# A change to a kernel

A Trainium2 kernel in raw Bass. Each change is traced through the code before it is run; then its result is given, and at the end why.

## The inputs

From the reference program:

~~~python
D_MODEL = 1024
BATCH = 1
SEQ = 128
DEPTH = 2
DEC_BATCH = 1
DEC_SEQ = 256
PAST_LEN = 128
GRID_W = 64
D_MIX = D_MODEL
ATT_WIDTH = D_MIX // 4
SSD_WIDTH = 3 * D_MIX // 8
RWKV_WIDTH = D_MIX - ATT_WIDTH - SSD_WIDTH
SSD_HEAD_DIM = 64
SSD_HEADS = SSD_WIDTH // SSD_HEAD_DIM
SSD_GROUPS = 2
SSD_STATE = 64
SSD_CONV = 5
SSD_CHUNK = 128
SSD_CONV_DIM = SSD_WIDTH + 2 * SSD_GROUPS * SSD_STATE
RWKV_HEAD_DIM = 64
RWKV_HEADS = RWKV_WIDTH // RWKV_HEAD_DIM
DECAY_LORA = 64
AAA_LORA = 64
GATE_LORA = 128
RWKV_GN_EPS = 64e-5
ATT_V_DIM = 64
ATT_HEADS = ATT_WIDTH // ATT_V_DIM
ATT_QK_DIM = ATT_V_DIM // 2
ATT_Q_BLOCK = 128
ROPE_BASE = 10000.0
N_GROUPS = 4
EXPERTS_PER_GROUP = 4
N_EXPERTS = N_GROUPS * EXPERTS_PER_GROUP
EXPERT_HIDDEN = D_MODEL // 4
NORM_EPS = 1e-6
N_IN = sum(IN_WIDTHS)
IN_SPLITS = tuple(sum(IN_WIDTHS[:i + 1]) for i in range(len(IN_WIDTHS) - 1))
kernel_name = 'hybrid_ssd_rwkv7_diffattn_hmoe_prefix_dit_step'
F32 = jnp.float32
~~~

The reference program's inputs, by name, type and shape:

~~~text
x_prompt: float32 [1, 128, 1024]
x_sample: float32 [1, 256, 1024]
c: float32 [1, 1024]
cache_attn_k: float32 [1, 2, 128, 4, 2, 32]
cache_attn_v: float32 [1, 2, 128, 4, 64]
state_ssd: float32 [1, 2, 2, 6, 64, 64]
state_rwkv: float32 [1, 2, 2, 6, 64, 64]
c_ctx: float32 [1024]
ada_w: float32 [2, 1024, 6144]
ada_b: float32 [2, 6144]
norm1_g: float32 [2, 1024]
norm2_g: float32 [2, 1024]
w_in: float32 [2, 1024, 3212]
ssd_conv_w: float32 [2, 5, 640]
ssd_conv_b: float32 [2, 640]
ssd_dt_bias: float32 [2, 2, 6]
ssd_a_log: float32 [2, 2, 6]
ssd_d: float32 [2, 6]
ssd_norm_g: float32 [2, 384]
rwkv_w0: float32 [2, 2, 384]
rwkv_w2: float32 [2, 2, 64, 384]
rwkv_a0: float32 [2, 2, 384]
rwkv_a2: float32 [2, 2, 64, 384]
rwkv_g2: float32 [2, 128, 384]
rwkv_kk: float32 [2, 384]
rwkv_ka: float32 [2, 384]
rwkv_rk: float32 [2, 6, 64]
rwkv_ln_g: float32 [2, 384]
rwkv_ln_b: float32 [2, 384]
att_qnorm_g: float32 [2, 32]
att_knorm_g: float32 [2, 32]
att_lambda: float32 [2, 4, 32]
att_onorm_g: float32 [2, 64]
w_out: float32 [2, 1024, 1024]
moe_wg: float32 [2, 1024, 4]
moe_bg: float32 [2, 4]
moe_we: float32 [2, 1024, 16]
moe_be: float32 [2, 16]
moe_w1: float32 [2, 16, 1024, 256]
moe_w3: float32 [2, 16, 1024, 256]
moe_w2: float32 [2, 16, 256, 1024]
~~~

## The kernel

This version passes the check below. Parts that the changes do not touch are left out, as marked.

~~~python
import math
from contextlib import ExitStack
import numpy as np
import concourse.bass as bass
from concourse import mybir
F32 = mybir.dt.float32
BF16 = mybir.dt.bfloat16
F32R = mybir.dt.float32r
ACT = mybir.ActivationFunctionType
ALU = mybir.AluOpType
AXX = mybir.AxisListType.X
P = 128
D = 1024
KD = D // P
DEPTH = 2
CTX, LAT = 128, 256
NT = CTX + LAT
TT = NT // P
# ... lines 19 to 22 left out
EXPERTS, HIDDEN = 16, 256
SLOT = KD * 256
RING = 6
# ... lines 26 to 39 left out
ADA_SLOT0 = IN_SLOT0 + N_INS
LORA_SLOT = ADA_SLOT0 + ADA_LATER
# ... lines 42 to 49 stand in the diff
C_COS = C_LVT + 7 * 128
C_SIN = C_COS + LAT
# ... lines 52 to 58 stand in the diff
NA = sum(n for _, n in ROWS_A)
NB = sum(n for _, n in ROWS_B)
# ... lines 61 to 64 left out
    _at += _c
BC = dict(dt_bias=0, a_log=12, d=24, rbias=30, lam=50, lami=178)
# ... lines 67 to 73 stand in the diff
    put(C_ONE, np.ones((P, P)))
    put(C_B32, (i // 32 == j // 32) / 32.0)
# ... lines 76 to 102 left out
    c[:, C_SCAN:C_SCAN + NT] = (np.arange(NT) % P != 0)[None, :]
    c[:, C_IOTA:C_IOTA + 4] = [4, 3, 2, 1]
# ... lines 105 to 110 stand in the diff
    return np.array([[x, 1.0 - x] for x in li], np.float32)
def job_order():
    def ada(q):
        return ([(f"at{q - 1}", "v")] if q > ADA_EARLY else []) + [(f"ar{q}", "a")]
    jobs = [(f"ar{q}", "a") for q in range(ADA_EARLY)]
    jobs += [("sum1", "a"), ("prmA", "v"), ("prmB", "v"), ("sst", "v"), ("rst", "v"), ("kct", "v"), ("ada", "v"), ("dt", "v")]
    for slot in IN_SLOTS:
# ... lines 118 to 157 left out
    jobs += [(f"var{j}", "a") for j in range(NJ)]
    jobs += [(f"bon{j}", "v") for j in range(NJ)]
# ... lines 160 to 167 stand in the diff
        self.n, self.by, self.count, self.before = n, by, count, before
def job_table(order):
    table, counts, listed = {}, {"v": 0, "a": 0}, []
    for n, (name, by) in enumerate(order):
        counts[by] += 1
        table[name] = Job(n, by, counts[by], listed[n - 8] if n >= 8 else None)
# ... lines 174 to 178 left out
def build(nc, A, O, consts_d, lconst_d):
    with ExitStack() as ctx:
        def sb(name, n, dt=F32):
            return ctx.enter_context(nc.sbuf_tensor(name, [P, n], dt))
        twice = [("ring", RING * SLOT), ("h_t", KD * NT), ("y_t", KD * NT), ("rkv", 9 * NT), ("ar_b", 9216), ("ar_a", 7680)]
        with ExitStack() as first:
            ring, h_t, y_t, rkv_f, ar_b, ar_a = [first.enter_context(nc.sbuf_tensor(name, [P, n], F32)) for name, n in twice]
        ring_r, h_r, y_r, rkv_r, ar_br, ar_ar = [ctx.enter_context(nc.sbuf_tensor(name + "_r", [P, n], F32R)) for name, n in twice]
        cst = sb("cst", C_N)
# ... lines 188 to 190 left out
        vtok = sb("vtok", TT * NT)[:, :].rearrange("p (t n) -> p t n", t=TT)
# ... lines 192 to 196 left out
        gs = sb("gs", 32)[:, :].rearrange("p (m s) -> p m s", s=2)
# ... lines 198 to 200 left out
        bktok = sb("bktok", 4 * NT)[:, :].rearrange("p (d w n) -> p d w n", d=2, w=2)
        xwa = bktok[:, 1, 0, :]
        srk = sb("srk", 384)[:, :].rearrange("p (d j v) -> p d j v", d=2, j=3)
        sri = sb("sri", 384)[:, :].rearrange("p (d j v) -> p d j v", d=2, j=3)
# ... lines 205 to 211 stand in the diff
        ident, ones = cc(C_ID), cc(C_ONE)
        slot = lambda k: ring[:, (k % RING) * SLOT:(k % RING + 1) * SLOT]
        slot8 = lambda k: slot(k).rearrange("p (c n) -> p c n", c=KD)
        slot2 = lambda k: slot(k).rearrange("p (c n) -> p c n", c=2)
        hv = h_t[:, :].rearrange("p (c t) -> p c t", t=NT)
# ... lines 217 to 242 left out
        rhs_b = h_t[:, 0:768].rearrange("p (g i v) -> p g i v", g=4, i=3)
# ... lines 244 to 250 stand in the diff
        xbcp = ar_b[:, 0:1960].rearrange("p (c t) -> p c t", t=392)
        conv = ar_b[:, 1960:3900].rearrange("p (c t) -> p c t", t=CONVW)
        zz = ar_b[:, 3900:5052].rearrange("p (c t) -> p c t", t=NT)
        tok = ar_b[:, 5052:6588].rearrange("p (t n) -> p t n", t=TT)
# ... lines 255 to 270 stand in the diff
        def in_width(n):
# ... lines 272 to 293 left out
        lg, rg1, rg2, rg3 = s3(0, 20), s3(60, 4), s3(72, 4), s3(84, 16)
        rg4, rg5, rg6 = s3(132, 4), s3(144, 4), s3(156, 4)
        r1, r2, r3, r4, r5 = (s3(168 + 3 * k, 1) for k in range(5))
        gate = s3(190, 16)
        names = ("bank_full emptied_v emptied_a v_chain a_chain par_in bc_in init_in wsmall_in stats_sq mod_ready "
                 "h_part h_ready x_ready conv_raw conv_in conv_done dt_pre dt_sp dt_one cs_pre cs_exp xw_ready s_ready "
# ... lines 300 to 307 stand in the diff
        ring_free = ctx.enter_context(nc.semaphore("ring_free"))
# ... lines 309 to 315 left out
        table, totals = job_table(job_order())
# ... lines 317 to 331 left out
        def _(sp):
# ... lines 333 to 337 left out
            with sp.Fori(0, DEPTH) as l:
# ... lines 339 to 377 left out
                for k in range(PRE_SLOTS):
# ... lines 379 to 383 left out
                    if k < ADA_FIRST or ADA_SLOT0 <= k < LORA_SLOT:
                        n = k if k < ADA_FIRST else k - ADA_SLOT0 + ADA_FIRST
                        sp.dma_start(slot8(k), dl("ada_w").rearrange("a (c p) n -> p (a c) n", p=P)[:, :, 256 * n:256 * n + 256]).then_inc(full, 16)
                    elif k < ADA_SLOT0:
                        parts = IN_SLOTS[k - IN_SLOT0]
                        c0, w = parts[0][1], in_width(k - IN_SLOT0)
                        sp.dma_start(slot8(k)[:, :, 0:w], dl("w_in").rearrange("a (c p) n -> p (a c) n", p=P)[:, :, c0:c0 + w]).then_inc(full, 16)
                    elif k == LORA_SLOT:
# ... lines 392 to 394 left out
                        sp.dma_start(slot(k)[:, 768:1152], dl("rwkv_g2").rearrange("a p n -> p (a n)")).then_inc(full, 16)
# ... lines 396 to 408 stand in the diff
            if k % RING == LORA_SLOT % RING and k >= LORA_SLOT:
                v += EXTRA
            return v
        def lring(l, i):
            return l * (16 * (LAYER_SLOTS // RING) + (EXTRA if i == LORA_SLOT % RING else 0))
        @block.gpsimd
        def _(g):
            def clear(i):
                g.wait_ge(engine_done, i * 3 + 3)
                g.sem_inc(gone_on, 1)
                for s in cleared:
                    g.sem_clear(s)
                g.sem_inc(go_on, 1)
            def mask_step(s):
                for g4 in range(4):
                    up = g4 < 2
# ... lines 425 to 432 stand in the diff
                so = stg[0:64, 0:768].rearrange("p (d i g n) -> p d i g n", d=2, i=3, g=2)
                for d in range(2):
                    for gg in range(2):
                        g.dma_start(O[4][0, bass.ds(l, 1), d, 3 * gg:3 * gg + 3].rearrange("a i p n -> p (a i) n"), so[:, d, :, gg, :]).then_inc(stored, 16)
                g.wait_ge(S["stage_kv"], 1)
                g.dma_start(O[2][0, bass.ds(l, 1)].rearrange("a t h m k -> (a t) (h m k)"), stg[:, 768:1024]).then_inc(stored, 16)
                g.dma_start(O[3][0, bass.ds(l, 1)].rearrange("a t h k -> (a t) (h k)"), vat[:, 0, :]).then_inc(stored, 16)
                g.wait_ge(stored, l * 128 + 96)
                g.sem_inc(S["out_free"], 1)
                for d in range(2):
                    g.wait_ge(S["decay_exp"], 4 * d + 4)
                    g.tensor_tensor(f_rho[d][:, :, :], rkv[:, 0:3, :], en[:, :, :], ALU.mult).then_inc(S["rho_ready"], 1)
# ... lines 445 to 447 left out
                for d in range(2):
# ... lines 449 to 454 stand in the diff
                g.wait_ge(S["tok_done"], 2 * t + 2)
                dst = O[0][0] if t == 0 else O[1][0, 128 * (t - 1):128 * t]
                g.dma_start(dst, xin[:, t, :]).then_inc(stored, 16)
            g.wait_ge(stored, DEPTH * 128 + 48)
        @block.tensor
        def _(pe):
            tb = [pre_table]
            def claim(name):
                job = tb[0][name]
                if job.before is not None:
                    pe.wait_ge(S["emptied_" + job.before.by], job.before.count)
                return bank(job)
            def mm(out, lhsT, rhs, start=True, stop=True):
                return pe.matmul(out, lhsT, rhs, start=start, stop=stop)
            def mm3(out, lhi, llo, rhi, rlo, start, stop):
                pe.matmul(out, lhi, rhi, start=start, stop=False)
                pe.matmul(out, lhi, rlo, start=False, stop=False)
                return pe.matmul(out, llo, rhi, start=False, stop=stop)
            def full(ins):
                ins.then_inc(S["bank_full"], 1)
            def tr(out, in_, n=P):
                return pe.transpose(out, in_, ident[0:n, 0:n])
# ... lines 477 to 489 left out
            with pe.Fori(0, DEPTH) as l:
                def arrived(k):
                    pe.wait_ge(ring_full[k % RING], lring(l, k % RING) + ring_value(k))
                def used(ins):
                    ins.then_inc(ring_free, 1)
# ... lines 495 to 524 left out
                pe.sem_inc(S["passed"], 1)
# ... lines 526 to 530 left out
                pe.sem_inc(S["passed"], 1)
# ... lines 532 to 553 left out
                pe.sem_inc(S["passed"], 1)
# ... lines 555 to 845 left out
                for c in range(KD):
                    pe.wait_ge(S["h2_ready"], c + 1)
                    pe.wait_ge(S["hc2_ready"], c + 1)
                    i = mm(b[0:20, 0:NT], wrt[:, c, :], hv[:, c, :], c == 0, c == KD - 1)
                full(i)
                pe.wait_ge(S["emptied_v"], table["rtr"].count)
                b = claim("rt")
# ... lines 853 to 903 stand in the diff
            for t in range(TT):
# ... lines 905 to 910 left out
        def _(v):
            cnt = counter()
            tb = [pre_table]
            def do(ins, name="v_chain"):
                step(v, cnt, ins, name)
            def filled(name):
                v.wait_ge(S["bank_full"], tb[0][name].n + 1)
                return bank(tb[0][name])
            def tell(name):
                cnt[name] = cnt.get(name, 0) + 1
                v.sem_inc(S[name], 1)
# ... lines 922 to 927 left out
                do(v.tensor_copy(x_t[:, c, :], filled(f"x{c}")[:, 0:NT]), "emptied_v")
# ... lines 929 to 932 left out
            with v.Fori(0, DEPTH) as l:
# ... lines 934 to 936 left out
                do(v.tensor_copy(par[:, 0:NA], b[:, 0:NA]), "emptied_v")
                b = filled("prmB")
                do(v.tensor_copy(par[:, NA:NA + NB], b[:, 0:NB]), "emptied_v")
                b = filled("sst")
                do(v.tensor_copy(bktok[:, 0, 0, :], b[:, 0:384]), "emptied_v")
                b = filled("rst")
                do(v.tensor_copy(sri[:, :, :, :].rearrange("p d j v -> p (d j v)"), b[:, 0:384]), "emptied_v")
                b = filled("kct")
                do(v.tensor_copy(kct[:, :, :].rearrange("p j t -> p (j t)"), b[:, 0:256]), "emptied_v")
# ... lines 946 to 1003 left out
                do(v.tensor_copy(csc[:, :, :, :].rearrange("p w t u -> p (w t u)"), b[:, 0:72]), "emptied_v")
# ... lines 1005 to 1024 left out
                    do(v.tensor_copy(loc[:, t].rearrange("p d i v -> p (d i v)"), b[:, 0:384]), "emptied_v")
# ... lines 1026 to 1105 left out
                    do(v.tensor_copy(o_at[:, j, P * t:P * t + P], b[:, 0:P]), "emptied_v")
# ... lines 1107 to 1178 left out
                        do(v.tensor_copy(rhs_b[:, g4], b[:, 0:192].rearrange("p (i v) -> p i v", i=3)), "emptied_v")
# ... lines 1180 to 1188 left out
                            do(v.tensor_copy(yo, bv), "emptied_v")
# ... lines 1190 to 1199 left out
                            do(v.tensor_copy(sri[:, d], srk[:, d]), "rwkv_st")
# ... lines 1201 to 1227 left out
                v.wait_ge(S["h2_part"], 1)
# ... lines 1229 to 1231 left out
                b = filled("rtr")
                do(v.tensor_copy(lg_rows, b[0:20, 0:NT]), "emptied_v")
# ... lines 1234 to 1247 stand in the diff
                e3 = rg3.rearrange("p t (g e) -> p t g e", g=4)
# ... lines 1249 to 1251 left out
                first_max(rg4, r2, rg5)
# ... lines 1253 to 1258 stand in the diff
                do(TS(r4, r3, 1.0, None, ALU.add))
# ... lines 1260 to 1303 stand in the diff
                meet(v, l + 1)
                cnt.clear()
        @block.scalar
        def _(a):
            cnt = counter()
            tb = [pre_table]
            def do(ins, name="a_chain"):
                step(a, cnt, ins, name)
            def filled(name):
                a.wait_ge(S["bank_full"], tb[0][name].n + 1)
                return bank(tb[0][name])
            def tell(name):
                cnt[name] = cnt.get(name, 0) + 1
                a.sem_inc(S[name], 1)
            def act(out, in_, f, **kw):
                return a.activation(out, in_, f, **kw)
# ... lines 1320 to 1328 left out
            with a.Fori(0, DEPTH) as l:
# ... lines 1330 to 1352 left out
                    a.sem_inc(S["passed"], 1)
                    if n >= 2:
                        a.wait_ge(ring_free, l * LAYER_SLOTS + (RING + k - 1))
                        a.sem_inc(S["passed"], 1)
# ... lines 1357 to 1501 left out
                for s in range(3):
# ... lines 1503 to 1520 left out
                    if s == 0:
                        a.wait_ge(S["out_free"], 1)
# ... lines 1523 to 1526 left out
                for j in range(NJ):
# ... lines 1528 to 1533 stand in the diff
                do(act(rs[:, :], rs[:, :], ACT.Exp, scale=-0.5), "h2_part")
# ... lines 1535 to 1562 stand in the diff
            for t in range(TT):
# ... lines 1564 to 1568 left out
def kernel(**inputs):
# ... lines 1570 to 1575 left out
    for name, value in inputs.items():
        value = _np.ascontiguousarray(value)
        arrays["in_" + name] = value
# ... lines 1579 to 1585 stand in the diff
    r = _run(nc, [arrays], core_ids=[0])
    return tuple(r.results[0][f"out_{i}"] for i in range(len(_OUTS)))
~~~

## The check

Each version is built for the chip and then run in the instruction-level simulator with its race detector on. The run must end, and the outputs must be finite and agree with the reference within bounds. A version can fail by a data race, a semaphore race, a deadlock, NaN or inf, wrong values, a read of memory that it has not written, or a refusal by the build. The simulator fills memory that was never written with NaN and refuses most reads of bytes that still belong to an earlier tile.

## Change 1, to the kernel above

~~~diff
--- before.py
+++ after.py
@@ -42,8 +42,15 @@
 ADA_GROUPS, ADA_EARLY = (ADA_FIRST + ADA_LATER) // 2, ADA_FIRST // 2
 OUT_SLOT = LORA_SLOT + 1
 PRE_SLOTS = OUT_SLOT + 4
-LAYER_SLOTS = PRE_SLOTS + 3 * EXPERTS
-assert PRE_SLOTS % RING == 0 and LAYER_SLOTS % RING == 0 and RING == 6
+PAIRS = 2 * NT
+SPILL = (PAIRS - 1) // P
+BLOCKS = EXPERTS + SPILL
+SORTED = PAIRS + P
+MOE_SEQ = [(b, i) for n in range(BLOCKS + 1) for b, i in ((n, 0), (n, 1), (n - 1, 2)) if 0 <= b < BLOCKS]
+MOE_SLOT = {part: PRE_SLOTS + n for n, part in enumerate(MOE_SEQ)}
+IDLE_SLOTS = -(PRE_SLOTS + len(MOE_SEQ)) % RING
+LAYER_SLOTS = PRE_SLOTS + len(MOE_SEQ) + IDLE_SLOTS
+assert LAYER_SLOTS % RING == 0 and RING == 6
 C_ID, C_ONE, C_B32, C_B64, C_UI, C_LI, C_US, C_LS, C_ROT, C_NF, C_NB = (128 * i for i in range(11))
 C_LV = 128 * 11
 C_LVT = C_LV + 7 * 128
@@ -52,7 +59,9 @@
 C_SCAN = C_SIN + LAT
 C_IOTA = C_SCAN + NT
 C_EPS, C_GN, C_KKB = C_IOTA + 4, C_IOTA + 5, C_IOTA + 6
-C_N = C_IOTA + 8
+C_ROW = C_IOTA + 8
+C_N = C_ROW + PAIRS // P
+C_ALL = C_N + SORTED
 ROWS_A = [("conv_w", 25), ("conv_b", 5), ("ssd_g", 3), ("w0", 6), ("a0", 6), ("kk", 3), ("ka", 3), ("rk", 3),
           ("ln_g", 3), ("ln_b", 3), ("qn", 1), ("kn", 1), ("on", 1)]
 ROWS_B = [("ada_b", 48), ("n1", 8), ("n2", 8)]
@@ -67,7 +76,7 @@
 NBC = 180
 SH1, SC1, G1, SH2, SC2, G2 = (8 * i for i in range(6))
 def shape_constants():
-    c = np.zeros((P, C_N), np.float32)
+    c = np.zeros((P, C_ALL), np.float32)
     i, j = np.arange(P)[:, None], np.arange(P)[None, :]
     put = lambda at, m: c.__setitem__((slice(None), slice(at, at + m.shape[1])), m.astype(np.float32))
     put(C_ID, i == j)
@@ -105,6 +114,8 @@
     c[:, C_EPS] = 1e-6
     c[:, C_GN] = 64e-5
     c[:, C_KKB] = 8 * math.log(2.0)
+    put(C_ROW, i + P * np.arange(PAIRS // P)[None, :])
+    c[:, C_N:] = np.arange(SORTED)[None, :]
     return c
 def layer_constants():
     li = [0.8 - 0.6 * math.exp(-0.3 * l) for l in range(DEPTH)]
@@ -160,8 +171,16 @@
     jobs += [(f"gt{j}", "v") for j in range(NJ)]
     jobs += [(f"out{m}", "v") for m in range(KD)]
     jobs += [("sum2", "a"), ("rtr", "v"), ("rt", "v")]
-    jobs += [(f"gb{e}", "a") for e in range(EXPERTS)]
-    jobs += [(f"ytr{c}", "v") for c in range(KD)]
+    jobs += [(f"ht{t}{hf}", "a") for t in range(TT) for hf in range(2)]
+    jobs += [("rank", "v"), ("gs0", "a"), ("gs1", "a"), ("pb0", "a"), ("pb1", "a")]
+    jobs += [(f"hg{c}{hf}", "av"[hf]) for c in range(KD) for hf in range(2)]
+    for b in range(BLOCKS + 1):
+        if b < BLOCKS:
+            jobs += [(f"up{b}", "v")]
+        if b > 0:
+            jobs += [(f"dn{b - 1}0", "v"), (f"dn{b - 1}1", "v")]
+    jobs += [(f"yt{i}{hf}", "v") for i in range(PAIRS // P) for hf in range(2)]
+    jobs += [(f"un{c}", "v") for c in range(KD)]
     return jobs
 class Job:
     def __init__(self, n, by, count, before):
@@ -205,7 +224,7 @@
         stg = sb("stg", 1024)
         sml = sb("sml", 420)
         rs = sb("rs", NT)
-        zer = sb("zer", 512, BF16)
+        itab = sb("itab", 32, mybir.dt.int32)
         ps = ctx.enter_context(nc.psum_tensor("ps", [P, 8, 512], F32))
         def cc(at, n=128):
             return cst[:, at:at + n]
@@ -244,7 +263,32 @@
         nu_b = h_t[:, 768:1536].rearrange("p (g i v) -> p g i v", g=4, i=3)
         lg_rows = ar_b[0:20, 2304:2688]
         sq2 = ar_b[:, 0:3072].rearrange("p (c t) -> p c t", t=NT)
-        gates = ar_a[:, 0:EXPERTS * NT].rearrange("p (e t) -> p e t", t=NT)
+        iota = vtok.rearrange("p t n -> p (t n)")[:, 0:SORTED]
+        htok_hi = y_r[:, :].rearrange("p (t d) -> p t d", t=TT)
+        htok_lo = rkv_r[:, 0:3072].rearrange("p (t d) -> p t d", t=TT)
+        htok = ar_b[:, 3072:6144].rearrange("p (t d) -> p t d", t=TT)
+        pick = ar_ar[:, 0:2304].rearrange("p (t s) -> p t s", t=TT)
+        gpick = ar_a[:, 2304:6912].rearrange("p (k t s) -> p k t s", k=2, t=TT)
+        hgt = ar_b[:, 0:KD * SORTED].rearrange("p (c s) -> p c s", s=SORTED)
+        gsb = ar_b[:, 7168:7168 + SORTED]
+        sh2 = [ar_b[:, 8064 + 256 * k:8320 + 256 * k] for k in range(2)]
+        hid2 = [ar_b[:, 8576 + 256 * k:8832 + 256 * k].rearrange("p (m s) -> p m s", m=2) for k in range(2)]
+        gm2 = [ar_b[:, 9088:9216], rs[:, 0:128]]
+        stage2 = [h_t[:, 1024 * k:1024 * k + 1024].rearrange("p (c s) -> p c s", c=KD) for k in range(2)]
+        yst = ar_a[:, 0:KD * SORTED].rearrange("p (c s) -> p c s", s=SORTED)
+        place = y_r[:, 0:2304].rearrange("p (i t) -> p i t", t=NT)
+        ys_hi = [ar_br[:, 1024 * i:1024 * i + 1024] for i in range(6)]
+        ys_lo = [ar_br[:, 6144 + 1024 * i:7168 + 1024 * i] for i in range(3)] + [rkv_r[:, 1024 * i:1024 * i + 1024] for i in range(3)]
+        posb = bktok.rearrange("p d w n -> p (d w n)")[:, 0:768].rearrange("p (k t) -> p k t", k=2)
+        rsc = bktok.rearrange("p d w n -> p (d w n)")[:, 768:1536]
+        hot = rsc[:, 0:144].rearrange("p (k t u) -> p k t u", k=3, t=3)
+        where = rsc[:, 144:192].rearrange("p (t u) -> p t u", t=3)
+        spot = rsc[:, 192:288].rearrange("p (k t u) -> p k t u", k=2, t=3)
+        cnt16, inc16, off16, xs16, xi16, xe16, q16, v16 = (rsc[:, 288 + 16 * k:304 + 16 * k] for k in range(8))
+        own, own2 = (rsc[:, 416 + 80 * k:496 + 80 * k].rearrange("p (j u) -> p j u", u=16) for k in range(2))
+        tabf = rsc[:, 576:602]
+        cntb = rsc[:, 608:608 + BLOCKS]
+        pos2 = rsc[:, 640:646].rearrange("p (k t) -> p k t", k=2)
         loc = h_t[:, 0:1152].rearrange("p (t d i v) -> p t d i v", t=3, d=2, i=3)
         sin = h_t[:, 1152:2304].rearrange("p (t d i v) -> p t d i v", t=3, d=2, i=3)
         xwt = h_t[:, 2304:3072].rearrange("p (g d i v) -> p g d i v", g=2, d=2, i=3)
@@ -255,16 +299,7 @@
         qk = ar_b[:, 6588:8124].rearrange("p (c t) -> p c t", t=NT)
         vat = ar_b[:, 8124:8892].rearrange("p (t n) -> p t n", t=TT)
         f_al, f_rho, f_be, f_ka = ([three(ar_b, 4 * d + k) for d in range(2)] for k in range(4))
-        hid_hi = ar_br[:, 0:768].rearrange("p (m t) -> p m t", m=2)
-        hid_lo = ar_br[:, 768:1536].rearrange("p (m t) -> p m t", m=2)
-        sh = ar_b[:, 1536:2304].rearrange("p (m t) -> p m t", m=2)
-        th = ar_b[:, 2304:3072].rearrange("p (m t) -> p m t", m=2)
-        h_hi = ar_br[:, 3072:6144].rearrange("p (c t) -> p c t", t=NT)
-        h_lo = h_r[:, :].rearrange("p (c t) -> p c t", t=NT)
-        w_hi = [[y_r[:, 0:1024], y_r[:, 1024:2048]], [rkv_r[:, 0:1024], rkv_r[:, 1024:2048]],
-                [y_r[:, 2048:3072], rkv_r[:, 2048:3072]]]
         w_lo = lambda k: ring_r[:, (k % RING) * SLOT:(k % RING + 1) * SLOT]
-        ytok = ar_a[:, 0:TT * D].rearrange("p (t d) -> p t d", t=TT)
         hin_hi = ar_ar[:, 0:3072].rearrange("p (c t) -> p c t", t=NT)
         hin_lo = ar_ar[:, 3072:6144].rearrange("p (c t) -> p c t", t=NT)
         w_in_hi = [[ar_ar[:, 6144:7168], y_r[:, 0:1024]], [y_r[:, 1024:2048], y_r[:, 2048:3072]]]
@@ -300,8 +335,8 @@
                  "csr_read ec_ready d_ready e_ready cd_ready g_ready ssd_y yssd_sq stage_ssd stage_rwkv stage_kv "
                  "lam_pre lam_exp qk_sq qk_rs qk_ready sc_max sc_exp w_ready o_ready att_done kk_sq kk_max kk_rs "
                  "lora_ready decay_pre decay_exp f_ready nw_ready x1_ready s0_ready rwkv_y bon_in gn_c gn_rs y_ready "
-                 "x2_ready h2_part h2_ready rt_pre rt_exp gate_ready moe_y moe_tok out_free xin_in rwkv_st zx s_moe "
-                 "t_moe t2_moe hp_moe hi_moe lo_moe hhi_moe hlo_moe hc_ready hc2_ready kx_ready rho_ready hhi_in hlo_in hi_in lo_in mask_in mask_done hid_moe tok_done sn_rs on_rs passed").split()
+                 "x2_ready h2_part h2_ready rt_pre rt_exp gate_ready out_free xin_in rwkv_st zx s_moe "
+                 "hc_ready hc2_ready kx_ready rho_ready hhi_in hlo_in hi_in lo_in mask_in mask_done ht_hi ht_lo hot_ready pos_ready tab_ready pad_zero y_zero iota_in pick_ready gpick_ready hg_v stage_in hid_ready place_ready ys_hi tok_done sn_rs on_rs passed").split()
         S = {n: ctx.enter_context(nc.semaphore(n)) for n in names}
         cleared = [S[n] for n in names if n not in ("par_in", "bc_in", "init_in", "wsmall_in", "xin_in")]
         ring_full = [ctx.enter_context(nc.semaphore(f"ring_full{i}")) for i in range(RING)]
@@ -396,13 +431,20 @@
                     else:
                         m = k - OUT_SLOT
                         sp.dma_start(slot2(k), dl("w_out").rearrange("a (c p) n -> p (a c) n", p=P)[:, 2 * m:2 * m + 2, :]).then_inc(full, 16)
-                with sp.Fori(0, EXPERTS // 2) as j:
-                    for e in range(2):
-                        for i, name in enumerate(("moe_w1", "moe_w3", "moe_w2")):
-                            k = PRE_SLOTS + 3 * e + i
-                            src = A[name].rearrange("l e a b -> (l e) a b")[bass.ds(l * EXPERTS + j * 2 + e, 1)]
-                            sp.wait_ge(ring_free, before + j * 6 + (k + 1))
-                            sp.dma_start(slot8(k) if i < 2 else slot2(k), src.rearrange("a (c p) n -> p (a c) n", p=P)).then_inc(ring_full[k % RING], 16)
+                def expert_part(k, e, i):
+                    src = A[("moe_w1", "moe_w3", "moe_w2")[i]].rearrange("l e a b -> (l e) a b")[bass.ds(l * EXPERTS + e, 1)]
+                    sp.wait_ge(ring_free, before + (k + 1))
+                    sp.dma_start(slot8(k) if i < 2 else slot2(k), src.rearrange("a (c p) n -> p (a c) n", p=P)).then_inc(ring_full[k % RING], 16)
+                spilled = {}
+                for b, i in MOE_SEQ:
+                    if b >= EXPERTS and b not in spilled:
+                        if b == EXPERTS:
+                            sp.wait_ge(S["tab_ready"], 1)
+                        spilled[b] = sp.value_load(itab[0:1, BLOCKS + b - EXPERTS:BLOCKS + b - EXPERTS + 1], min_val=0, max_val=EXPERTS - 1)
+                    expert_part(MOE_SLOT[b, i], b if b < EXPERTS else spilled[b], i)
+                for k in range(LAYER_SLOTS - IDLE_SLOTS, LAYER_SLOTS):
+                    sp.wait_ge(ring_free, before + (k + 1))
+                    sp.sem_inc(ring_full[k % RING], 16)
         EXTRA = 32
         def ring_value(k):
             v = 16 * (k // RING + 1)
@@ -425,8 +467,6 @@
                     for n, (dst, mk) in enumerate(((m_l2, C_US if up else C_LS), (m_m1, C_UI if up else C_LI), (m_m2, C_UI if up else C_LI))):
                         g.wait_ge(S["mask_in"], 12 * s + 3 * g4 + n + 1)
                         g.tensor_tensor(dst[:, g4], dst[:, g4], cc(mk).unsqueeze(1).to_broadcast([P, 3, P]), ALU.mult).then_inc(S["mask_done"], 1)
-            g.memset(zer[:, :], 0.0).then_inc(S["zx"], 1)
-            g.wait_ge(S["zx"], 1)
             clear(0)
             with g.Fori(0, DEPTH) as l:
                 g.wait_ge(S["stage_ssd"], 2)
@@ -449,6 +489,15 @@
                     g.dma_start(O[5][0, bass.ds(l, 1), d].rearrange("a i p n -> p (a i) n"), ro[:, 6 * d:6 * d + 6, :]).then_inc(stored, 16)
                 mask_step(1)
                 mask_step(2)
+                g.wait_ge(S["bank_full"], table["rt"].n + 1)
+                g.memset(hgt[:, :, PAIRS:SORTED], 0.0).then_inc(S["pad_zero"], 1)
+                g.memset(gsb[:, PAIRS:SORTED], 0.0).then_inc(S["pad_zero"], 1)
+                for t in range(TT):
+                    g.wait_ge(S["ht_hi"], t + 1)
+                    g.tensor_tensor(htok_lo[:, t, :], htok[:, t, :], htok_hi[:, t, :], ALU.subtract).then_inc(S["ht_lo"], 1)
+                g.wait_ge(S["bank_full"], table[f"hg{KD - 1}1"].n + 1)
+                g.memset(yst[:, 0:4, :], 0.0).then_inc(S["y_zero"], 1)
+                g.memset(yst[:, 4:8, :], 0.0).then_inc(S["y_zero"], 1)
                 g.wait_ge(stored, l * 128 + 128)
                 clear(l + 1)
             for t in range(TT):
@@ -853,51 +902,92 @@
                 for t in range(TT):
                     i = tr(b[:, 20 * t:20 * t + 20], lg_rows[:, P * t:P * t + P], 20)
                 full(i)
-                pe.wait_ge(S["gate_ready"], 1)
-                for e in range(EXPERTS):
-                    b = claim(f"gb{e}")
+                for t in range(TT):
+                    for hf in range(2):
+                        b = claim(f"ht{t}{hf}")
+                        for c in range(4):
+                            i = tr(b[:, P * c:P * c + P], hv[:, 4 * hf + c, P * t:P * t + P])
+                        full(i)
+                pe.wait_ge(S["hot_ready"], 1)
+                b = claim("rank")
+                for t in range(TT):
+                    for t0 in range(t):
+                        mm(b[:, 16 * t:16 * t + 16], ones, hot[:, 2, t0, :], t0 == 0, False)
+                    mm(b[:, 16 * t:16 * t + 16], cc(C_US), hot[:, 2, t, :], t == 0, True)
+                for t in range(TT):
+                    i = mm(b[:, 48:64], ones, hot[:, 2, t, :], t == 0, t == TT - 1)
+                full(i)
+                for hf in range(2):
+                    b = claim(f"gs{hf}")
+                    for k in range(2):
+                        for t in range(TT):
+                            if hf == 0:
+                                pe.wait_ge(S["gpick_ready"], 3 * k + t + 1)
+                            i = mm(b[:, 0:384], ones, gpick[:, k, t, 384 * hf:384 * hf + 384], k == 0 and t == 0, k == 1 and t == TT - 1)
+                    full(i)
+                for k in range(2):
+                    b = claim(f"pb{k}")
                     for t in range(TT):
-                        i = mm(b[:, P * t:P * t + P], gate[:, t, e:e + 1].to_broadcast([P, P]), ident)
+                        i = mm(b[:, P * t:P * t + P], pos2[:, k, t:t + 1].to_broadcast([P, P]), ident)
                     full(i)
-                pe.wait_ge(S["emptied_a"], table[f"gb{EXPERTS - 1}"].count)
-                pe.wait_ge(S["hlo_moe"], 1)
-                for q in range(6):
-                    pe.matmul(ps[:, q, :], zer[:, 0:P], zer[:, :], start=True, stop=False, skip_group_check=True)
-                with pe.Fori(0, EXPERTS // 2) as jj:
-                    for e in range(2):
-                        k = PRE_SLOTS + 3 * e
-                        w = [w_lo(k + i3) for i3 in range(3)]
+                pe.wait_ge(S["pick_ready"], 3)
+                pe.wait_ge(S["ht_lo"], TT)
+                for c in range(KD):
+                    for hf in range(2):
+                        b = claim(f"hg{c}{hf}")
+                        for t in range(TT):
+                            for n, part in enumerate((htok_hi, htok_lo)):
+                                i = mm(b[:, 0:384], part[:, t, P * c:P * c + P], pick[:, t, 384 * hf:384 * hf + 384],
+                                       t == 0 and n == 0, t == TT - 1 and n == 1)
+                        full(i)
+                def expert_up(e):
+                    pe.wait_ge(S["stage_in"], e + 1)
+                    b = claim(f"up{e}")
+                    for i3 in range(2):
+                        k = MOE_SLOT[e, i3]
+                        arrived(k)
                         for m in range(2):
-                            n = 2 * e + m
-                            for i3, read in ((0, "s_moe"), (1, "t_moe")):
-                                if m == 0:
-                                    pe.wait_ge(S["lo_moe"], jj * 6 + (3 * e + i3 + 1))
-                                pe.wait_ge(S[read], jj * 4 + (n + 1))
-                                for c in range(KD):
-                                    whi = w_hi[i3][c // 4][:, 256 * (c % 4) + P * m:256 * (c % 4) + P * m + P]
-                                    wlo = w[i3][:, 256 * c + P * m:256 * c + P * m + P]
-                                    i = mm3(ps[:, 6 + i3, 0:NT], whi, wlo, h_hi[:, c, :], h_lo[:, c, :], c == 0, c == KD - 1)
-                                i.then_inc(S["hp_moe"], 1)
-                        pe.wait_ge(S["hp_moe"], jj * 8 + (4 * e + 4))
-                        pe.sem_inc(ring_free, 2)
-                        pe.wait_ge(S["lo_moe"], jj * 6 + (3 * e + 3))
-                        for m in range(2):
-                            pe.wait_ge(S["t2_moe"], jj * 4 + (2 * e + m + 1))
-                            for t in range(TT):
-                                for hf in range(2):
-                                    lh = [x[:, m, P * t:P * t + P] for x in (hid_hi, hid_lo)]
-                                    rh = [w_hi[2][m][:, 512 * hf:512 * hf + 512], w[2][:, 1024 * m + 512 * hf:1024 * m + 512 * hf + 512]]
-                                    for x, y in ((0, 0), (0, 1), (1, 0)):
-                                        i = pe.matmul(ps[:, 2 * t + hf, :], lh[x], rh[y], start=False, stop=False, skip_group_check=True)
-                        i.then_inc(ring_free, 1)
-                for q in range(6):
-                    i = pe.matmul(ps[:, q, :], zer[:, 0:P], zer[:, :], start=False, stop=True, skip_group_check=True)
-                i.then_inc(S["moe_y"], 1)
-                pe.wait_ge(S["moe_tok"], 6)
+                            for c in range(KD):
+                                i = mm(b[:, 256 * i3 + P * m:256 * i3 + P * m + P], slot8(k)[:, c, P * m:P * m + P], stage2[e % 2][:, c, :], c == 0, c == KD - 1)
+                        if i3 == 0:
+                            used(i)
+                    full(i)
+                def expert_down(e):
+                    k = MOE_SLOT[e, 2]
+                    arrived(k)
+                    pe.wait_ge(S["hid_ready"], e + 1)
+                    for hf in range(2):
+                        b = claim(f"dn{e}{hf}")
+                        for c in range(4):
+                            d0 = P * (4 * hf + c)
+                            for m in range(2):
+                                i = mm(b[:, P * c:P * c + P], slot2(k)[:, m, d0:d0 + P], hid2[e % 2][:, m, :], m == 0, m == 1)
+                        full(i)
+                for n in range(BLOCKS + 1):
+                    if n < BLOCKS:
+                        expert_up(n)
+                        pe.wait_ge(S["bank_full"], table[f"up{n}"].n + 1)
+                        pe.sem_inc(ring_free, 1)
+                    if n > 0:
+                        expert_down(n - 1)
+                        pe.wait_ge(S["bank_full"], table[f"dn{n - 1}1"].n + 1)
+                        pe.sem_inc(ring_free, 1)
+                pe.sem_inc(ring_free, IDLE_SLOTS)
+                pe.wait_ge(S["emptied_v"], table[f"dn{BLOCKS - 1}1"].count)
+                for i6 in range(PAIRS // P):
+                    for hf in range(2):
+                        b = claim(f"yt{i6}{hf}")
+                        for c in range(4):
+                            i = tr(b[:, P * c:P * c + P], yst[:, 4 * hf + c, P * i6:P * i6 + P])
+                        full(i)
+                pe.wait_ge(S["place_ready"], 6)
+                pe.wait_ge(S["ys_hi"], 12)
+                pe.wait_ge(S["emptied_v"], table["yt51"].count)
                 for c in range(KD):
-                    b = claim(f"ytr{c}")
-                    for t in range(TT):
-                        i = tr(b[:, P * t:P * t + P], ytok[:, t, P * c:P * c + P])
+                    b = claim(f"un{c}")
+                    for i6 in range(PAIRS // P):
+                        for n, part in enumerate((ys_hi, ys_lo)):
+                            i = mm(b[:, 0:NT], part[i6][:, P * c:P * c + P], place[:, i6, :], i6 == 0 and n == 0, i6 == 5 and n == 1)
                     full(i)
                 meet(pe, l + 1)
             tb[0] = post_table
@@ -1234,14 +1324,14 @@
                 b = filled("rt")
                 rb = bcr[:, BC["rbias"]:BC["rbias"] + 20].unsqueeze(1).to_broadcast([P, 3, 20])
                 do(TTT(lg, b[:, 0:60].rearrange("p (t u) -> p t u", t=3), rb, ALU.add), "emptied_v")
-                iota = cc(C_IOTA, 4).unsqueeze(1).to_broadcast([P, 3, 4])
+                iota4 = cc(C_IOTA, 4).unsqueeze(1).to_broadcast([P, 3, 4])
                 b4 = lambda a: a.to_broadcast([P, 3, 4])
-                def first_max(src, top, hot):
+                def first_max(src, top, mark):
                     do(v.tensor_reduce(top, src, AXX, ALU.max))
-                    do(TTT(hot, src, b4(top), ALU.is_equal))
-                    do(TTT(hot, hot, iota, ALU.mult))
-                    do(v.tensor_reduce(r5, hot, AXX, ALU.max))
-                    do(TTT(hot, hot, b4(r5), ALU.is_equal))
+                    do(TTT(mark, src, b4(top), ALU.is_equal))
+                    do(TTT(mark, mark, iota4, ALU.mult))
+                    do(v.tensor_reduce(r5, mark, AXX, ALU.max))
+                    do(TTT(mark, mark, b4(r5), ALU.is_equal))
                 g4_, e16 = lg[:, :, 0:4], lg[:, :, 4:20].rearrange("p t (g e) -> p t g e", g=4)
                 first_max(g4_, r1, rg1)
                 do(TTT(rg2, g4_, b4(r1), ALU.subtract), "rt_pre")
@@ -1253,6 +1343,10 @@
                 do(STT(out=rg4, in0=rg5, scalar=NEG, in1=rg4, op0=ALU.mult, op1=ALU.add))
                 first_max(rg4, r3, rg6)
                 do(TTT(r3, r3, r2, ALU.subtract), "rt_pre")
+                grp = rg1.unsqueeze(3).to_broadcast([P, 3, 4, 4])
+                for k, one in ((0, rg5), (1, rg6)):
+                    do(TTT(hot[:, k].rearrange("p t (g e) -> p t g e", g=4), one.unsqueeze(2).to_broadcast([P, 3, 4, 4]), grp, ALU.mult))
+                do(TTT(hot[:, 2], hot[:, 0], hot[:, 1], ALU.add), "hot_ready")
                 v.wait_ge(S["rt_exp"], 2)
                 do(v.tensor_reduce(r1, rg2, AXX, ALU.add))
                 do(v.reciprocal(r1, r1))
@@ -1260,44 +1354,89 @@
                 do(v.reciprocal(r4, r4))
                 do(TTT(r4, r4, r1, ALU.mult))
                 do(TTT(r3, r3, r4, ALU.mult))
-                do(TTT(rg5, rg5, b4(r4), ALU.mult))
-                do(TTT(rg6, rg6, b4(r3), ALU.mult))
-                do(TTT(rg5, rg5, rg6, ALU.add))
-                gt_ = gate.rearrange("p t (g e) -> p t g e", g=4)
-                for gg in range(4):
-                    do(TTT(gt_[:, :, gg, :], rg5, b4(rg1[:, :, gg:gg + 1]), ALU.mult), "gate_ready" if gg == 3 else "v_chain")
-                v.wait_ge(S["hhi_moe"], 1)
-                do(TTT(h_lo, hv, h_hi, ALU.subtract), "hlo_moe")
-                v.wait_ge(S["emptied_a"], table[f"gb{EXPERTS - 1}"].count)
-                tell("t_moe")
-                with v.Fori(0, EXPERTS // 2) as jj:
-                    for e in range(2):
-                        for i3 in range(3):
-                            k = PRE_SLOTS + 3 * e + i3
-                            v.wait_ge(S["hi_moe"], jj * 12 + (6 * e + 2 * i3 + 2))
-                            for hf in range(2):
-                                part = slice(1024 * hf, 1024 * hf + 1024)
-                                i = TTT(w_lo(k)[:, part], slot(k)[:, part], w_hi[i3][hf], ALU.subtract)
-                            i.then_inc(S["lo_moe"], 1)
-                        for m in range(2):
-                            n = 2 * e + m
-                            v.wait_ge(S["hp_moe"], jj * 8 + (2 * n + 2))
-                            v.wait_ge(S["s_moe"], jj * 4 + (n + 2))
-                            TTT(th[:, m, :], ps[:, 7, 0:NT], sh[:, m, :], ALU.mult).then_inc(S["t_moe"], 1)
-                            v.wait_ge(S["t_moe"], jj * 4 + (n + 2))
-                            TTT(th[:, m, :], th[:, m, :], gates[:, bass.ds(jj * 2 + e, 1), :].rearrange("p a t -> p (a t)"),
-                                ALU.mult).then_inc(S["hid_moe"], 1)
-                            v.wait_ge(S["hid_moe"], jj * 8 + (2 * n + 1))
-                            v.tensor_copy(hid_hi[:, m, :], th[:, m, :]).then_inc(S["hid_moe"], 1)
-                            v.wait_ge(S["hid_moe"], jj * 8 + (2 * n + 2))
-                            TTT(hid_lo[:, m, :], th[:, m, :], hid_hi[:, m, :], ALU.subtract).then_inc(S["t2_moe"], 1)
-                            v.wait_ge(S["t2_moe"], jj * 4 + (n + 1))
-                v.wait_ge(S["moe_y"], 1)
+                v.wait_ge(S["iota_in"], 16)
+                b = filled("rank")
+                do(v.tensor_copy(cnt16, b[:, 48:64]))
+                do(v.tensor_tensor_scan(inc16, ones[:, 0:16], cnt16, 0.0, ALU.mult, ALU.add))
+                do(TTT(off16, inc16, cnt16, ALU.subtract))
+                do(TTT(where, b[:, 0:48].rearrange("p (t u) -> p t u", t=3), off16.unsqueeze(1).to_broadcast([P, 3, 16]), ALU.add), "emptied_v")
+                do(TTT(spot, hot[:, 0:2], where.unsqueeze(1).to_broadcast([P, 2, 3, 16]), ALU.mult))
+                do(v.tensor_reduce(pos2, spot, AXX, ALU.add), "pos_ready")
+                for k, g_ in ((0, r4), (1, r3)):
+                    for t in range(TT):
+                        do(TS(gpick[:, k, t, :], iota[:, 0:PAIRS], pos2[:, k, t:t + 1], g_[:, t, :], ALU.is_equal, ALU.mult), "gpick_ready")
                 for t in range(TT):
+                    do(TS(pick[:, t, :], iota[:, 0:PAIRS], pos2[:, 0, t:t + 1], None, ALU.is_equal))
+                    do(STT(out=pick[:, t, :], in0=iota[:, 0:PAIRS], scalar=pos2[:, 1, t:t + 1], in1=pick[:, t, :], op0=ALU.is_equal, op1=ALU.add), "pick_ready")
+                do(TS(xs16, cnt16, float(P), None, ALU.is_gt))
+                do(STT(out=xs16, in0=cnt16, scalar=float(2 * P), in1=xs16, op0=ALU.is_gt, op1=ALU.add))
+                do(v.tensor_tensor_scan(xi16, ones[:, 0:16], xs16, 0.0, ALU.mult, ALU.add))
+                do(TTT(xe16, xi16, xs16, ALU.subtract))
+                jj = iota[:, 0:SPILL].unsqueeze(2).to_broadcast([P, SPILL, 16])
+                by5 = lambda a: a.unsqueeze(1).to_broadcast([P, SPILL, 16])
+                do(TTT(own, by5(xe16), jj, ALU.is_le))
+                do(TTT(own2, by5(xi16), jj, ALU.is_gt))
+                do(TTT(own, own, own2, ALU.mult))
+                do(TS(q16, xe16, -float(P), float(P), ALU.mult, ALU.add))
+                do(TTT(v16, cnt16, q16, ALU.subtract))
+                do(TTT(q16, off16, q16, ALU.add))
+                do(v.tensor_copy(tabf[:, 0:16], off16))
+                do(v.tensor_copy(cntb[:, 0:16], cnt16))
+                tail = slice(16, 16 + SPILL)
+                do(TTT(own2, own, by5(q16), ALU.mult))
+                do(v.tensor_reduce(tabf[:, tail], own2, AXX, ALU.add))
+                do(STT(out=tabf[:, tail], in0=iota[:, 0:SPILL], scalar=float(P), in1=tabf[:, tail], op0=ALU.mult, op1=ALU.add))
+                do(TTT(own2, own, by5(v16), ALU.mult))
+                do(v.tensor_reduce(cntb[:, tail], own2, AXX, ALU.add))
+                do(STT(out=cntb[:, tail], in0=iota[:, 0:SPILL], scalar=-float(P), in1=cntb[:, tail], op0=ALU.mult, op1=ALU.add))
+                do(TTT(own2, own, by5(iota[:, 0:16]), ALU.mult))
+                do(v.tensor_reduce(tabf[:, BLOCKS:BLOCKS + SPILL], own2, AXX, ALU.add))
+                do(v.tensor_copy(itab[:, 0:26], tabf), "tab_ready")
+                for c in range(KD):
+                    b = filled(f"hg{c}1")
+                    do(v.tensor_copy(hgt[:, c, 384:768], b[:, 0:384]), "emptied_v")
+                    tell("hg_v")
+                def gate_row(e):
+                    at = v.value_load(itab[0:1, e:e + 1], min_val=0, max_val=PAIRS)
+                    do(STT(out=gm2[e % 2], in0=iota[:, 0:P], scalar=cntb[:, e:e + 1], in1=gsb[:, bass.ds(at, P)], op0=ALU.is_lt, op1=ALU.mult))
+                    return at
+                def hidden(e):
+                    b = filled(f"up{e}")
+                    v.wait_ge(S["s_moe"], e + 1)
+                    sh = sh2[e % 2].rearrange("p (m s) -> p m s", m=2)
+                    do(TTT(sh, b[:, 256:512].rearrange("p (m s) -> p m s", m=2), sh, ALU.mult), "emptied_v")
+                    do(TTT(hid2[e % 2], sh, gm2[e % 2].unsqueeze(1).to_broadcast([P, 2, P]), ALU.mult), "hid_ready")
+                def gather_out(e, at):
                     for hf in range(2):
-                        do(v.tensor_copy(ytok[:, t, 512 * hf:512 * hf + 512], ps[:, 2 * t + hf, :]), "moe_tok")
+                        b = filled(f"dn{e}{hf}")
+                        dst = yst[:, 4 * hf:4 * hf + 4, bass.ds(at, P)]
+                        do(TTT(dst, b[:, :].rearrange("p (c s) -> p c s", c=4), dst, ALU.add), "emptied_v")
+                v.wait_ge(S["emptied_a"], table["gs1"].count)
+                v.wait_ge(S["pad_zero"], 2)
+                at = {0: gate_row(0)}
+                for i6 in range(6):
+                    if i6 == 0:
+                        v.wait_ge(S["emptied_a"], table["pb1"].count)
+                    do(TS(place[:, i6, :], posb[:, 0, :], cst[:, C_ROW + i6:C_ROW + i6 + 1], None, ALU.is_equal))
+                    do(STT(out=place[:, i6, :], in0=posb[:, 1, :], scalar=cst[:, C_ROW + i6:C_ROW + i6 + 1], in1=place[:, i6, :],
+                           op0=ALU.is_equal, op1=ALU.add), "place_ready")
+                for n in range(BLOCKS + 1):
+                    if n < BLOCKS:
+                        hidden(n)
+                        if n + 1 < BLOCKS:
+                            at[n + 1] = gate_row(n + 1)
+                    if n == 1:
+                        v.wait_ge(S["y_zero"], 2)
+                    if n > 0:
+                        gather_out(n - 1, at[n - 1])
+                for i6 in range(6):
+                    for hf in range(2):
+                        b = filled(f"yt{i6}{hf}")
+                        v.wait_ge(S["ys_hi"], 2 * i6 + hf + 1)
+                        part = slice(512 * hf, 512 * hf + 512)
+                        do(TTT(ys_lo[i6][:, part], b[:, :], ys_hi[i6][:, part], ALU.subtract), "emptied_v")
                 for c in range(KD):
-                    b = filled(f"ytr{c}")
+                    b = filled(f"un{c}")
                     for n, (st, lo, hi) in enumerate(seg):
                         do(STT(out=x_t[:, c, lo:hi], in0=b[:, lo:hi], scalar=mod[:, G2 + c, st:st + 1], in1=x_t[:, c, lo:hi],
                                op0=ALU.mult, op1=ALU.add), "emptied_v" if n == 1 else "v_chain")
@@ -1528,6 +1667,7 @@
                     b = filled(f"var{j}")
                     do(act(dx[:, j, :], b[:, 0:NT], ACT.Ln, scale=1.0 / 64, bias=cst[:, C_GN:C_GN + 1]), "emptied_a")
                     do(act(dx[:, j, :], dx[:, j, :], ACT.Exp, scale=-0.5), "gn_rs")
+                a.dma_start(iota, consts_d[:, C_N:C_ALL]).then_inc(S["iota_in"], 16)
                 a.wait_ge(S["mod_ready"], 2)
                 b = filled("sum2")
                 do(act(rs[:, :], b[:, 0:NT], ACT.Ln, scale=1.0 / D, bias=eps), "emptied_a")
@@ -1535,28 +1675,43 @@
                 for c in range(KD):
                     a.wait_ge(S["x2_ready"], KD + c + 1)
                     do(act(hv[:, c, P:NT], hv[:, c, P:NT], ACT.Identity, scale=gs[:, 8 + c, 0:1], bias=mod[:, SH2 + c, 0:1]), "h2_ready")
-                a.wait_ge(S["hc2_ready"], KD)
-                do(act(h_hi, hv, ACT.Copy), "hhi_moe")
+                for t in range(TT):
+                    for hf in range(2):
+                        b = filled(f"ht{t}{hf}")
+                        do(act(htok_hi[:, t, 512 * hf:512 * hf + 512], b[:, :], ACT.Copy))
+                        do(act(htok[:, t, 512 * hf:512 * hf + 512], b[:, :], ACT.Copy), "emptied_a")
+                    tell("ht_hi")
                 a.wait_ge(S["rt_pre"], 2)
                 do(act(rg2, rg2, ACT.Exp), "rt_exp")
                 do(act(r3, r3, ACT.Exp), "rt_exp")
-                for e in range(EXPERTS):
-                    b = filled(f"gb{e}")
-                    do(act(gates[:, e, :], b[:, 0:NT], ACT.Copy), "emptied_a")
-                tell("s_moe")
-                with a.Fori(0, EXPERTS // 2) as jj:
-                    for e in range(2):
-                        for i3 in range(3):
-                            k = PRE_SLOTS + 3 * e + i3
-                            a.wait_ge(ring_full[k % RING], jj * 16 + (lring(l, k % RING) + ring_value(k)))
-                            a.sem_inc(S["passed"], 1)
-                            a.wait_ge(ring_free, jj * 6 + (l * LAYER_SLOTS + (RING + k - 2)))
-                            for hf in range(2):
-                                act(w_hi[i3][hf], slot(k)[:, 1024 * hf:1024 * hf + 1024], ACT.Copy).then_inc(S["hi_moe"], 1)
-                        for m in range(2):
-                            n = 2 * e + m
-                            a.wait_ge(S["hp_moe"], jj * 8 + (2 * n + 1))
-                            act(sh[:, m, :], ps[:, 6, 0:NT], ACT.Silu).then_inc(S["s_moe"], 1)
+                for hf in range(2):
+                    b = filled(f"gs{hf}")
+                    do(act(gsb[:, 384 * hf:384 * hf + 384], b[:, 0:384], ACT.Copy), "emptied_a")
+                for k in range(2):
+                    b = filled(f"pb{k}")
+                    do(act(posb[:, k, :], b[:, 0:NT], ACT.Copy), "emptied_a")
+                for c in range(KD):
+                    b = filled(f"hg{c}0")
+                    do(act(hgt[:, c, 0:384], b[:, 0:384], ACT.Copy), "emptied_a")
+                def staged(e):
+                    at = a.value_load(itab[0:1, e:e + 1], min_val=0, max_val=PAIRS)
+                    do(act(stage2[e % 2], hgt[:, :, bass.ds(at, P)], ACT.Copy), "stage_in")
+                a.wait_ge(S["tab_ready"], 1)
+                a.wait_ge(S["pad_zero"], 2)
+                a.wait_ge(S["hg_v"], KD)
+                staged(0)
+                staged(1)
+                for e in range(BLOCKS):
+                    b = filled(f"up{e}")
+                    if e > 1:
+                        a.wait_ge(S["emptied_v"], table[f"up{e - 2}"].count)
+                    do(act(sh2[e % 2], b[:, 0:256], ACT.Silu), "s_moe")
+                    if e + 2 < BLOCKS:
+                        staged(e + 2)
+                for i6 in range(6):
+                    for hf in range(2):
+                        b = filled(f"yt{i6}{hf}")
+                        do(act(ys_hi[i6][:, 512 * hf:512 * hf + 512], b[:, :], ACT.Copy), "ys_hi")
                 meet(a, l + 1)
                 cnt.clear()
             tb[0] = post_table
@@ -1579,7 +1734,7 @@
         aps[name] = nc.dram_tensor("in_" + name, value.shape, _mybir.dt.float32, kind="ExternalInput").ap()
     arrays["shape_constants"] = shape_constants()
     arrays["layer_constants"] = layer_constants()
-    consts = nc.dram_tensor("shape_constants", (P, C_N), _mybir.dt.float32, kind="ExternalInput").ap()
+    consts = nc.dram_tensor("shape_constants", (P, C_ALL), _mybir.dt.float32, kind="ExternalInput").ap()
     lconst = nc.dram_tensor("layer_constants", (DEPTH, 2), _mybir.dt.float32, kind="ExternalInput").ap()
     outs = [nc.dram_tensor(f"out_{i}", s, _mybir.dt.float32, kind="ExternalOutput").ap() for i, s in enumerate(_OUTS)]
     build(nc, aps, outs, consts, lconst)
~~~

### Trace

1. Hunks in order.
- Constants: PAIRS=768, SPILL=767//128=5, BLOCKS=21, SORTED=896; MOE_SEQ has 63 parts; IDLE_SLOTS pads the layer to a multiple of 6. cst gains C_ROW; an iota table of 896 columns stays in DRAM.
- Jobs: gb/ytr become ht, rank, gs, pb, hg, up/dn, yt, un.
- Views: `zer` becomes `itab`; new views alias ar_b, ar_a, y, rkv, bktok, h_t, vtok, rs.
- Semaphores: names swapped.
- SP: the expert loop is unrolled, with spill experts read by `value_load`.
- GpSimd: the zer memset goes; pad memsets, `htok_lo` subtracts and yst memsets arrive.
- PE, Vector, Scalar: the expert phase is rewritten as sort, gather, experts, un-sort.
- Host: the constants widen to C_ALL.

2. Slots. n=0 gives (0,0),(0,1); n=1 gives (1,0),(1,1),(0,2); n=21 gives (20,2) alone. That is 42+21=63. The old assertion had PRE_SLOTS divisible by 6, so IDLE_SLOTS is 3 and SP adds 16 to `ring_full` for each. PE frees three with `pe.sem_inc(ring_free, IDLE_SLOTS)`. The counts per layer agree.

3. Table arithmetic. `tabf` is 26 wide: 16 starts, 5 spill starts, 5 spill experts, and SP reads column 21+b-16. An expert with count 300 has xs=2. Its first spill start is off+128+(j-xe)*128 with j=xe, which is off+128. Its count entry is cnt-128. An unused block gets start j*128 (at most 512) and count at most 0, so its gate row is zero. An empty last expert starts at 768, and 768+128=896 stays inside SORTED. In bounds.

4. bktok scratch. `rsc` has 768 columns: own ends at 496, own2 at 576, tabf at 602, cntb runs 608 to 629, pos2 640 to 646. There is no overlap among these.

5. ar_a. `yst` covers 0:7168, over `pick` and `gpick`. Could the zeroing hit a matmul read? `g.wait_ge(S["bank_full"], table[f"hg{KD - 1}1"].n + 1)` comes first, and PE's gs and hg matmuls are at or before that job. PSUM matmuls complete in program order, as the Trainium skill's TensorE page has it. Vector waits for `y_zero` at n==1, before the first gather_out. Closed.

6. sh2 reuse. `emptied_v` for up{e-2} fires on the first multiply, yet the second still reads `sh`. Can Scalar's Silu for block e overwrite it? Silu e needs up{e} in PSUM. Before expert_up(e), PE ran expert_down(e-2), whose `pe.wait_ge(S["hid_ready"], e + 1)` with e-2 substituted demands e-1 increments, and the (e-1)th is that very second multiply. Ordered.

7. hid2 and stage2. hidden(e) writes hid2[e%2] after gather_out(e-2) waited for both dn{e-2} banks, so PE has read it. staged(e+2) follows `filled(f"up{e}")`, so stage2 is free. Both hold.

8. ar_b, written out by column. `htok = ar_b[:, 3072:6144]`. `hgt = ar_b[:, 0:KD * SORTED]` with row c at 896c. lg_rows is 2304:2688. gsb is 7168:8064.
The pad `hgt[:, :, PAIRS:SORTED]` is 896c+768 to 896c+896:
c=0: 768:896; c=1: 1664:1792; c=2: 2560:2688; c=3: 3456:3584; c=4: 4352:4480; c=5: 5248:5376; c=6: 6144:6272; c=7: 7040:7168.
c=2 touches lg_rows, which is covered by the wait on job rt. c=3, 4 and 5 lie inside htok: 3456:3584 is in htok[:,0], 4352:4480 in htok[:,1], 5248:5376 in htok[:,2].

9. Question: what orders the pad memset against Scalar's write of htok? GpSimd does `g.wait_ge(S["bank_full"], table["rt"].n + 1)`, then `g.memset(hgt[:, :, PAIRS:SORTED], 0.0).then_inc(S["pad_zero"], 1)`. Scalar does `b = filled(f"ht{t}{hf}")`, then `act(htok[:, t, 512 * hf:512 * hf + 512], b[:, :], ACT.Copy)`. filled waits for ht00's `bank_full` only. PE goes from `full(i)` of rt straight to `claim("ht00")`, whose wait is on the job eight earlier, an out job. Neither PE nor Scalar waits for `pad_zero` there. The waits on `pad_zero` are `v.wait_ge(S["pad_zero"], 2)` after gs1 and `a.wait_ge(S["pad_zero"], 2)` before staged(0), both long after.

10. Could the order come the other way? GpSimd's `g.wait_ge(S["ht_hi"], t + 1)` stands after the memsets, so nothing makes the memset wait for Scalar. The two sets of writes are therefore unordered. For t=0, hf=0 the activation writes 3072:3584 while the memset writes 3456:3584. If the memset lands last, those 128 htok columns become zero and `htok_lo` becomes minus `htok_hi`. If it lands first, the pad holds finite leftovers that the gate row masks. The engines run in parallel and synchronize only through semaphores, as the Trainium skill's architecture page says, so no other ordering exists between GpSimd and Scalar.

11. Later hgt writers. Scalar's and Vector's hg copies cover columns 0:768 of each row, and follow PE's `pe.wait_ge(S["ht_lo"], TT)`, so htok is dead by then. Only the pad collides.

12. Remaining places. `ys_hi` and `ys_lo` cover ar_b after dn{20}; yt follows dn on PE. `place` in y_r follows Vector's wait on hg71, so htok_hi has been read. Operand pairs keep one dtype: pick with htok parts, place with ys parts, fp32 with fp32. GpSimd touches SBUF only. The vtok readers before the iota DMA are in left-out lines.

13. Weighing. The arithmetic, slot counts and expert pipeline hold. The pad memset against the htok copies is an unordered write pair over three 128-column ranges on every layer, present whatever the timing. A race detector should report it at the first layer, ahead of any wrong number it might cause. The forecast is a data race.

Verdict before the run: it fails with a data race (chance of passing: 5 in 100).

### Result

The version failed with a data race.

~~~text
RaceCondition: Single-core race (core 0)
WRITE(ar_b) without proper synchronization with prior op WRITE(ar_b) which is Pool instruction #52, but this WRITE is only synchronized with Pool instructions through #51.
Prior Instruction I-1223 :  PL Memset wait:S[bank_full]>=490 out=[dt.float32@ar_b_set+768:[[9216, 128], [896, 8], [1, 128]]] mode=Const constant=0  update:S[pad_zero]++1
Current Instruction I-10499 : ACT Activation wait:S[a_chain]>=11 out=[dt.float32@ar_b_set+3072:[[9216, 128], [1, 512]]] in=[dt.float32@ps_set+1024:[[4096, 128], [1, 512]], 0, 1, 0] func=ActivationFunctionType.Copy  update:S[emptied_a]++1
~~~

## Trying a fix

Steps 8 to 10 found this fault: Pool's `I-1223` memset, starting at column 768 of `ar_b`, meets Activation `I-10499`, 512 columns from 3072. The `hgt` pad needs clearing after all `htok` writes and the `htok_lo` reads; waiting for `ht_lo` supplies both.

~~~diff
--- before.py
+++ after.py
@@ -491,9 +491,10 @@
                 mask_step(2)
                 g.wait_ge(S["bank_full"], table["rt"].n + 1)
-                g.memset(hgt[:, :, PAIRS:SORTED], 0.0).then_inc(S["pad_zero"], 1)
                 g.memset(gsb[:, PAIRS:SORTED], 0.0).then_inc(S["pad_zero"], 1)
                 for t in range(TT):
                     g.wait_ge(S["ht_hi"], t + 1)
                     g.tensor_tensor(htok_lo[:, t, :], htok[:, t, :], htok_hi[:, t, :], ALU.subtract).then_inc(S["ht_lo"], 1)
+                g.wait_ge(S["ht_lo"], TT)
+                g.memset(hgt[:, :, PAIRS:SORTED], 0.0).then_inc(S["pad_zero"], 1)
                 g.wait_ge(S["bank_full"], table[f"hg{KD - 1}1"].n + 1)
                 g.memset(yst[:, 0:4, :], 0.0).then_inc(S["y_zero"], 1)
~~~

Each subtract follows Scalar's `ht_hi`, so three `ht_lo` counts put the pad memset after every write and read of `htok`. `pad_zero` still reaches 2, and its waiters come later; PE's wait for `ht_lo` does not depend on it, so no cycle appears. The memset may now run beside the `hg` copies, whose columns are disjoint. The main risk is a hidden second fault, such as the `iota` load over `vtok` with left-out readers. Chance of passing: 72 in 100.

The patched version failed with a data race.

~~~text
RaceCondition: Single-core race (core 0)
WRITE(ar_b) without proper synchronization with prior op READ(ar_b) which is DVE instruction #840, but this WRITE is only synchronized with DVE instructions through #835. The current op is SDMA packets on HWDGE queue of SP (qSPDynamicHW) engines 0,1,2,3,4,5,6,7,8,9,10,11,12,13,14,15 (#174 on engine 0).
Prior Instruction I-8994 : DVE TensorTensor wait:S[emptied_v]>=261 out=[dt.float32@ar_b_set+8576:[[9216, 128], [1, 256]]] in=[dt.float32@ar_b_set+8064:[[9216, 128], [1, 256]], dt.float32@ar_b_set+9088:[[9216, 128], [0, 2], [1, 128]]] op=AluOpType.mult  update:S[hid_ready]++1
[cut]
~~~

### A second try, on top of the first

The first fault is gone; the message, cut before the DMA's target, shows one that it hid. `I-8994` is the second multiply of `hidden(e)`, e even: columns 8064, 9088 and 8576. An SP DMA then writes `ar_b`, likely a load of the next layer in left-out lines. Each block has five DVE instructions, so #835 is the preceding `hid_ready` multiply. SP knows MoE progress only through `ring_free`; its last printed wait, at `LAYER_SLOTS`, needs part (20, 0) only. The replaced phase ended at column 6144 of `ar_b`; the change's views reach 9216, and `ys_hi` with `ys_lo` stay live until the `un` matmuls. SP must wait for those. Releasing the idle slots there and waiting for the layer's whole count also shields `ar_a`, `bktok`, `h_t` and `vtok`.

~~~diff
--- before.py
+++ after.py
@@ -446,4 +446,5 @@
                     sp.wait_ge(ring_free, before + (k + 1))
                     sp.sem_inc(ring_full[k % RING], 16)
+                sp.wait_ge(ring_free, before + (LAYER_SLOTS + RING))
         EXTRA = 32
         def ring_value(k):
@@ -974,5 +975,4 @@
                         pe.wait_ge(S["bank_full"], table[f"dn{n - 1}1"].n + 1)
                         pe.sem_inc(ring_free, 1)
-                pe.sem_inc(ring_free, IDLE_SLOTS)
                 pe.wait_ge(S["emptied_v"], table[f"dn{BLOCKS - 1}1"].count)
                 for i6 in range(PAIRS // P):
@@ -991,4 +991,6 @@
                             i = mm(b[:, 0:NT], part[i6][:, P * c:P * c + P], place[:, i6, :], i6 == 0 and n == 0, i6 == 5 and n == 1)
                     full(i)
+                pe.wait_ge(S["bank_full"], table[f"un{KD - 1}"].n + 1)
+                pe.sem_inc(ring_free, IDLE_SLOTS)
                 meet(pe, l + 1)
             tb[0] = post_table
~~~

SP now starts a new layer only after the last `un` matmul, which follows every Scalar, Vector and Pool use of the scratch. The new count assumes six initial credits in `ring_free`, as both `before + (k + 1)` and Scalar's `RING + k - 1` imply; otherwise SP would deadlock. PE needs nothing from SP's next layer before its release, so no cycle appears. A further hidden race or wrong value in never-reached code remains possible. Chance of passing: 70 in 100.

The patched version passed the check.

The run shows no race left and values within bounds; nothing was run on a chip. Together the hunks cure both faults, though the second hunk adds more order than needed: the next layer's ring loads, which write only ring slots, also wait for the last `un` matmul and lose their overlap. Its cause rests on left-out lines. "SP knows MoE progress only through `ring_free`" is false: SP also has `sp.wait_ge(S["tab_ready"], 1)`.

## Why change 1 failed

Accesses to overlapping bytes by two engines, at least one of them a write, need a semaphore path between them. The Trainium skill's architecture page says engines synchronize only through semaphores; the overlaps come from the code. Before the change Pool wrote nothing in `ar_b` during the expert phase, so Scalar's writes there met no Pool memset.

The result on a chip could be wrong (not run). If the memset landed between copy and subtract, `htok_lo` would be minus `htok_hi` there, and those columns would vanish.

The second fault's rule: a DMA that reuses a buffer must be ordered after the buffer's last use. A `ring_free` count tells SP that weights were read; it covers scratch only where the increments it needs come after the scratch's last use. The replaced phase left the upper third of `ar_b` alone, which likely let SP load there early. The patched version gives SP an end-of-layer count to wait for.

The trace in hindsight. Steps 8 to 10 decided the first failure: the pad pieces recount correctly, and the missing `pad_zero` wait is what the message reports. The job eight before `ht00` is `out3`, as step 9 says in kind. Step 12 is incomplete, as three of the six `ys_lo` parts lie in `rkv_r`. The slot count (63 parts, 3 idle), the table arithmetic and the `sh2` argument recount correctly.

No step followed SP from the last expert parts into the next layer, so the second fault was missed. Steps 6, 7 and 12 compare the expert phase's views with Scalar, Vector and PE; the DMA that collides stands in left-out lines, since every SP load that is printed writes a ring slot. Step 12 left the earlier `vtok` readers to left-out lines; the patched version ran to the end with no race reported there.

To carry over. When a change lays two views over one buffer, list the columns of strided pad writes as well as of the main data, and look for a semaphore wait between each overlapping pair of engines. A wait on an earlier producer's job does not order a memset against the next writer. When views grow or live longer, check also the DMA queue that runs ahead into the next layer: a count of freed ring slots covers other scratch only where the increments it needs follow that scratch's last use.
